# A change to a kernel

A Trainium2 kernel in raw Bass. Each change is traced through the code before it is run; then its result is given, and at the end why.

## The inputs

From the reference program:

~~~python
D_MODEL = 1024
BATCH = 1
SEQ = 128
DEPTH = 2
DEC_BATCH = 1
DEC_SEQ = 256
PAST_LEN = 128
GRID_W = 64
N_EVEN = (DEPTH + 1) // 2
N_ODD = DEPTH // 2
EPS = 1e-6
GLA_HEADS = 4
GLA_DK = D_MODEL // 16
GLA_DV = D_MODEL // 8
GLA_RANK = 16
GLA_CHUNK = 64
GLA_GATE_TAU = 16.0
GMLP_GROUPS = 4
GMLP_DIM = D_MODEL // 8
GMLP_CHUNK = 128
ATT_HEADS = 8
ATT_KV_HEADS = 2
HEAD_DIM = D_MODEL // ATT_HEADS
Q_BLOCK = 128
ROPE_THETA = 10000.0
MOE_GROUPS = 4
MOE_PER_GROUP = 8
N_EXPERTS = MOE_GROUPS * MOE_PER_GROUP
MOE_TOPK = 2
D_EXPERT = D_MODEL // 4
GLA_QK_W = GLA_HEADS * GLA_DK
GLA_V_W = GLA_HEADS * GLA_DV
GMLP_W = GMLP_GROUPS * GMLP_DIM
EVEN_SPLITS = (GLA_QK_W, 2 * GLA_QK_W, 2 * GLA_QK_W + GLA_V_W, 2 * GLA_QK_W + 2 * GLA_V_W,
               2 * GLA_QK_W + 2 * GLA_V_W + GLA_RANK, 2 * GLA_QK_W + 2 * GLA_V_W + 2 * GLA_RANK,
               2 * GLA_QK_W + 2 * GLA_V_W + 2 * GLA_RANK + GMLP_W)
EVEN_MIX = GLA_V_W + GMLP_W
ATT_Q_W = ATT_HEADS * HEAD_DIM
~~~

The reference program's inputs, by name, type and shape:

~~~text
x_prompt: float32 [1, 128, 1024]
x_sample: float32 [1, 256, 1024]
state_gla: float32 [1, 1, 2, 4, 64, 128]
cache_k: float32 [1, 1, 128, 2, 128]
cache_v: float32 [1, 1, 128, 2, 128]
c: float32 [1, 1024]
c_ctx: float32 [1024]
w_mod: float32 [2, 1024, 6144]
b_mod: float32 [2, 6144]
norm1_g: float32 [2, 1024]
norm2_g: float32 [2, 1024]
w_in_even: float32 [1, 1024, 2592]
w_gate_up: float32 [1, 2, 16, 256]
b_gate_up: float32 [1, 2, 256]
gla_norm_g: float32 [1, 128]
w_spatial: float32 [1, 4, 128, 128]
b_spatial: float32 [1, 4, 128]
w_out_even: float32 [1, 1024, 1024]
w_in_odd: float32 [1, 1024, 1536]
q_norm_g: float32 [1, 128]
k_norm_g: float32 [1, 128]
w_out_odd: float32 [1, 1024, 1024]
w_router_group: float32 [2, 1024, 4]
b_router_group: float32 [2, 4]
w_router_expert: float32 [2, 1024, 32]
b_router_expert: float32 [2, 32]
w_exp_gate: float32 [2, 32, 1024, 256]
w_exp_up: float32 [2, 32, 1024, 256]
w_exp_down: float32 [2, 32, 256, 1024]
final_norm_g: float32 [1024]
~~~

## The kernel

This version passes the check below. Parts that the changes do not touch are left out, as marked.

~~~python
from contextlib import ExitStack
import numpy as np
import concourse.bass as bass
from concourse import mybir
P = 128
D = 1024
KC = D // P
NB = 3
T = NB * P
EPS = 1e-6
COLS = 512
RING = 6
# ... lines 13 to 16 left out
GROUPS = 4
ATT_HEADS, KV_HEADS, HD = 8, 2, 128
N_EXP, PER_GROUP, MOE_GROUPS = 32, 8, 4
F_EXP = D // 4
PAIRS = N_EXP // 2
SLOTS = 32
HEAVY, LIGHT = 6, 10
PASSES = 2 * HEAVY + LIGHT
IN_TURN = [True, True] + [False, True] * (HEAVY - 2) + [False] * (LIGHT - HEAVY + 2)
PASS_LIST = [(place, part, heavy) for place, heavy in enumerate(IN_TURN) for part in range(1 + heavy)]
# ... lines 27 to 33 stand in the diff
AX = mybir.AxisListType
F32 = mybir.dt.float32
U32 = mybir.dt.uint32
# ... lines 37 to 39 left out
def shape_constants():
# ... lines 41 to 55 left out
    row = (t // GRID_W).astype(np.float32)[:, None] * inv
# ... lines 57 to 59 left out
    rope = np.ascontiguousarray(rope.reshape(2, P, 2, HD // 2).transpose(1, 0, 2, 3))
# ... lines 61 to 67 stand in the diff
        "k_dest": np.concatenate([np.broadcast_to(1.0 + i[:, None, None] + (T * np.arange(2))[None, :, None] + (P * np.arange(NB))[None, None, :],
# ... lines 69 to 71 left out
MOD_GROUPS = {
# ... lines 73 to 81 left out
    "norm_3": [(1, 5)],
# ... lines 83 to 89 stand in the diff
BACK_BANKS = (6, 3, 7, 5, 6, 3)
X_BANKS = (0, 1)
EVEN_PLAN = ["v0", 0, "v1", "wst", 1, "v2", 2, "g0", 3, "g1", 4, "g2", 5, "part", "vg0", 6, "sum", "vg1", 7, "vg2", "u0", "kdt", "u1", "states"]
def mods(group):
    start = 0
    for name, chunks in MOD_GROUPS.items():
        if name == group:
            return range(start, start + len(chunks))
        start += len(chunks)
# ... lines 99 to 103 left out
    first = of("front") + [("even_in", 0)]
# ... lines 105 to 110 left out
    second = of("norm_2") + [("odd_in", n) for n in range(3)] + of("attention") + [("odd_out", n) for n in range(2)] + of("norm_3")
    return first, second
FIRST, SECOND = weight_chunks()
# ... lines 114 to 130 left out
def build(nc, d, outs):
    ctx = ExitStack()
    sems = {}
    def S(name):
        if name not in sems:
            sems[name] = ctx.enter_context(nc.semaphore(name))
        return sems[name]
    address = {}
    def sb(name, cols, dt=F32, parts=P):
        address[name] = (nc.sbuf_base + 31) // 32 * 32
        return ctx.enter_context(nc.sbuf_tensor(name, [parts, cols], dt))
    with ctx:
# ... lines 143 to 146 left out
        gs_t = sb("shift_scale", 4 * D)
        gt_t = sb("gate_rows", 2 * D)
# ... lines 149 to 155 stand in the diff
        mod_bias = sb("mod_bias", COLS, F32R, parts=64)
# ... lines 157 to 159 left out
        psum = ctx.enter_context(nc.psum_tensor("psum", [P, 8, 512], F32))
        mod_rows = nc.dram_tensor("mod_rows", (2, 6, 2, D), F32, kind="Internal").ap()
        h_rows = [nc.dram_tensor(f"h_rows_{l}", (T, D), F32, kind="Internal").ap() for l in range(2)]
        X = x_t[:, :].rearrange("p (b n) -> p b n", b=NB)
        H = h_t[:, :].rearrange("p (b n) -> p b n", b=NB)
        HT = ht_t[:, :].rearrange("p (b k t) -> p b k t", b=NB, k=KC)
        GS = gs_t[:, :].rearrange("p (a s n) -> p a s n", a=2, s=2)
        GT = gt_t[:, :].rearrange("p (s n) -> p s n", s=2)
        RC = ring[:, :].rearrange("p (r k n) -> p r k n", r=RING, k=KC)
        RG = ring[:, :].rearrange("p (r e k n) -> p r e k n", r=RING, e=2, k=KC)
        RD = ring[:, :].rearrange("p (r e k n) -> p r e k n", r=RING, e=2, k=2)
        RS = ring[:, :].rearrange("p (r e n) -> p r e n", r=RING, e=2)
        def bank(b):
            return psum[:, b, :]
# ... lines 174 to 192 left out
        dest, unused = dest_unused[:, 0:6], dest_unused[:, 6:7]
# ... lines 194 to 247 left out
        PT = vg_(1536, "p (k n) -> p k n", k=3)
        OT = HT
        vx = View(ar)
        XT = vx(KC * 2 * SLOTS, "p (e k s) -> p e k s", e=2, k=KC)
        HTS = [vx(4 * SLOTS, "p (k s) -> p k s", k=2) for _ in range(2)]
        vx(256)
        XS = [vx(D) for _ in range(2)]
# ... lines 255 to 258 left out
            tile = rounded(name, "arena", vx.at, cols)
# ... lines 260 to 263 left out
        in_slot = vx(6 * P, "p (i s) -> p i s", i=6)
# ... lines 265 to 267 left out
        UPD_M = [vx(512) for _ in range(2)]
        key_add, key, rank, larger, light = vx(PAIRS), vx(PAIRS), vx(PAIRS), vx(PAIRS), vx(PAIRS)
        order = vx(PAIRS)
        LG = vx(NB * 36, "p (b n) -> p b n", b=NB)
        g_max, g_idx, g_sum, g_prob = vx(3), vx(3), vx(3), vx(3)
        g_tmp = vx(12, "p (b n) -> p b n", b=NB)
        e_mask = vx(NB * 32, "p (b n) -> p b n", b=NB)
        top_v = vx(NB * 8, "p (b n) -> p b n", b=NB)
        top_i = vx(NB * 8, "p (b n) -> p b n", b=NB)
        top_f = vx(NB * 2, "p (b n) -> p b n", b=NB)
        gates = vx(6, "p (j b) -> p j b", j=2)
        oh = [vx(NB * 32, "p (b n) -> p b n", b=NB) for _ in range(2)]
        rival = vx(NB * 2, "p (b n) -> p b n", b=NB)
# ... lines 281 to 283 left out
        ef, odd, slot_p, slot_c = vx(6), vx(6), vx(6), vx(6)
        rank_t, heavy_base, light_at, place_a, place_b = (vx(6) for _ in range(5))
        turn, turn_tmp = vx(PAIRS), vx(PAIRS)
        n_max, n_light, n_rounds, n_tmp, n_tmp2 = vx(1), vx(1), vx(1), vx(5), vx(5)
        rounds = vx(1)
# ... lines 289 to 297 stand in the diff
        token = [vx(2) for _ in range(2)]
        ACC = ht_t[:, :].rearrange("p (b n) -> p b n", b=NB)
# ... lines 300 to 336 left out
        def _(sp):
# ... lines 338 to 349 left out
            for j in range(len(FIRST)):
                if j == 2 * FRONT + 1:
                    for r in (0, 32):
                        sp.dma_start(bias_raw[r:r + 24, :], d["b_mod"].rearrange("l (n c) -> (l n) c", c=COLS)).then_inc(S("mod_small"), 16)
                        for part in range(2):
                            gains = d[("norm1_g", "norm2_g")[part]].rearrange("l (h c) -> (l h) c", c=COLS)
                            sp.dma_start(bias_raw[r + 24 + 4 * part:r + 28 + 4 * part, :], gains).then_inc(S("mod_small"), 16)
# ... lines 357 to 362 stand in the diff
                        before_first(3 * u + a)
# ... lines 364 to 369 stand in the diff
                        of_pair = sp.value_load(order[0:1, bass.ds(place, 1)].bitcast(U32), min_val=0, max_val=PAIRS - 1)
                        used = sp.snap(i * 2 + (u - 1))
                        sp.wait_ge(S(f"moe{l}_gate_up_used"), used)
# ... lines 373 to 395 left out
        def _(pool):
            def load(dst, src, sem):
                pool.dma_start(dst, src).then_inc(S(sem), 16)
            def load_rows(u, part, dst, sem):
                n = dst.shape[1]
                l = u // 2
                src = mod_rows[l, 3 * (u % 2) + part[0]:3 * (u % 2) + part[1]].rearrange("a s n -> (a s n)")
                pool.dma_start(dst, src.rearrange("(o n) -> o n", o=1).broadcast_to([P, n])).then_inc(S(sem), 16)
# ... lines 404 to 465 left out
            def experts(l):
                u = 2 * l + 1
                def M(name):
                    return S(f"moe{l}_{name}")
# ... lines 470 to 473 left out
                pool.memset(oh_sum[:, NB, :], 0.0).then_inc(S("rows_cleared"), 1)
                for v in range(2):
# ... lines 476 to 521 stand in the diff
            load(CK, d["cache_k"][0, 0].rearrange("t g n -> t (g n)"), "odd_small")
# ... lines 523 to 533 left out
            load_rows(3, (0, 2), gs_t[:, :], "rows_in")
# ... lines 535 to 541 stand in the diff
                pool.dma_start(dst, H[:, b, :]).then_inc(S("stored"), 16)
            pool.wait_ge(S("stored"), 16 * 9)
        @block.tensor
        def _(pe):
# ... lines 546 to 600 left out
            def mod_sum(i):
                l, part = MODS[i]
                bias = 12 * l + 2 * part
                gain = 24 + 4 * (part // 3) + 2 * l
                pe.wait_ge(S("mod_part_sb"), i + 1)
                gain_bank, to = MOD_BANKS[group_of(i)]
                parts = rest_buffers(i)[0]
                if i == FRONT:
                    pe.wait_ge(S("bias_ready"), 2)
                else:
                    pe.wait_ge(S("rest_row_ready"), i - FRONT)
                if scaled(i):
                    pe.matmul(psum[0:4, gain_bank, :], pick_bias[:, 2 * gain:2 * gain + 4], mod_bias[:, :], start=True, stop=True)
                pe.matmul(psum[0:4, to, :], pick[:, 0:4], parts, start=True, stop=False)
                pe.matmul(psum[0:4, to, :], pick_bias[:, 2 * bias:2 * bias + 4], mod_bias[:, :], start=False, stop=True).then_inc(S("mod_sum_ps"), 1)
# ... lines 616 to 781 left out
            def experts(l):
                u = 2 * l + 1
                def M(name):
                    return S(f"moe{l}_{name}")
# ... lines 786 to 798 left out
                logits(2).then_inc(S("routing_ps"), 1)
# ... lines 800 to 807 stand in the diff
                                   start=False, stop=(a == NB - 1))
                mm.then_inc(S("routing_ps"), 1)
# ... lines 810 to 827 stand in the diff
                            t = pe.transpose(psum[:, n, SLOTS * k:SLOTS * (k + 1)], XS[v][side, k:D:KC], ident[side, side])
                    t.then_inc(M("x_ps"), 1)
# ... lines 830 to 844 left out
                def one_pass(r, p):
                    q = r * PASSES + p
                    v = p % 2
                    place, part, heavy = PASS_LIST[p]
                    u = place % 2
                    new_weights = part == 0
# ... lines 851 to 863 stand in the diff
                                to = 2 * SLOTS * (1 - a) + SLOTS * e
                                mm = pe.matmul(psum[to:to + SLOTS, 2, 0:256], XT[:, e, k, :], RG[:, 3 * u + a, e, k, :],
                                               start=(k == 0), stop=(k == KC - 1))
# ... lines 867 to 874 stand in the diff
                    pe.sem_inc(S("pe_waited"), 1)
# ... lines 876 to 882 left out
                    for k in range(2):
                        for n in range(2):
                            for e in range(2):
                                to = 2 * SLOTS * n + SLOTS * e
                                mm = pe.matmul(psum[to:to + SLOTS, 4, :], HTS[v][:, k, SLOTS * e:SLOTS * (e + 1)],
# ... lines 888 to 892 left out
# ... lines 893 to 900 stand in the diff
                        one_pass(r, p)
                last = R * PASSES - 1
# ... lines 903 to 905 left out
            last = experts(0)
# ... lines 907 to 1007 left out
        def _(act):
            def norm_block(u, b):
                for n in range(2):
                    if u == 0:
                        act.wait_ge(S("x_loaded"), 32)
                    else:
                        act.wait_ge(S("x_updated"), 2 * NB * (u - 1) + 2 * b + n + 1)
                    cols = slice(n * 512, (n + 1) * 512)
                    a = act.activation(H[:, b, cols], X[:, b, cols], ACT.Square, scale=D ** -0.5, accum_out=ss[:, 2 * b + n:2 * b + n + 1])
                a.then_inc(S("squares"), 1)
                inverse_root(f"norm_{u}_{b}", ms[:, b:b + 1], rs[:, b:b + 1])
# ... lines 1019 to 1022 left out
            def mod_part_copy(i):
                act.wait_ge(S("mod_part_ps"), 2 * i + 2)
                act.copy(rest_buffers(i)[0], bank(MOD_BANKS[group_of(i)][0])).then_inc(S("mod_part_sb"), 1)
            def mod_row_copy(i):
                part_bank, sum_bank = MOD_BANKS[group_of(i)]
                _, rows, gains = rest_buffers(i)
                act.wait_ge(S("mod_sum_ps"), i - FRONT + 1)
                if scaled(i):
                    act.copy(gains, psum[0:4, part_bank, :])
                    act.activation(rows, psum[0:4, sum_bank, :], ACT.Identity, bias=1.0).then_inc(S("rest_row_ready"), 1)
                else:
                    act.copy(rows, psum[0:4, sum_bank, :]).then_inc(S("rest_row_ready"), 1)
            def mod_copies(chunks):
                for i in chunks:
                    mod_part_copy(i)
                    mod_row_copy(i)
# ... lines 1039 to 1135 left out
            def experts(l):
                u = 2 * l + 1
                def M(name):
                    return S(f"moe{l}_{name}")
# ... lines 1140 to 1149 left out
                mod_part_copy(mods(f"norm_{u}")[0])
# ... lines 1151 to 1162 stand in the diff
                def one_pass(r, p):
                    q = r * PASSES + p
                    v = p % 2
                    place, part, heavy = PASS_LIST[p]
                    last_of_pair = part == int(heavy)
                    act.wait_ge(M("gate_up"), q + 1)
                    if last_of_pair:
                        act.sem_inc(M("gate_up_used"), 1)
                    act.wait_ge(M("hidden"), q + 1)
                    act.activation(SGM[v], psum[2 * SLOTS:4 * SLOTS, 2, 0:256], ACT.Silu).then_inc(M("gated"), 1)
                    x_copy(q + 1)
                    act.wait_ge(M("token_looked_up"), q * 2 + 2)
                    act.wait_ge(M("back_ps"), q * 6 + 12)
                    act.wait_ge(M("down"), q + 3)
                    if last_of_pair:
# ... lines 1178 to 1184 stand in the diff
                        one_pass(r, p)
            experts(0)
            gate, gain = mods("norm_2")
# ... lines 1188 to 1241 left out
        def _(dve):
            links = [0]
            def link(ins):
                links[0] += 1
                ins.then_inc(S("dve_links"), 1)
                dve.wait_ge(S("dve_links"), links[0])
# ... lines 1248 to 1258 left out
            def norm_block(u, b):
                norm_root(u, b)
                norm_apply(u, b)
            def norm_apply(u, b):
                root = rs[:, b:b + 1]
# ... lines 1264 to 1270 stand in the diff
                s = min(b, 1)
                for n in range(2):
                    cols = slice(n * 512, (n + 1) * 512)
                    link(dve.scalar_tensor_tensor(H[:, b, cols], X[:, b, cols], root, GS[:, 1, s, cols], ALU.mult, ALU.mult))
                    dve.tensor_tensor(H[:, b, cols], H[:, b, cols], GS[:, 0, s, cols], ALU.add).then_inc(S("h_ready"), 1)
            def ht_low(u, b, at):
# ... lines 1277 to 1283 stand in the diff
                    dve.wait_ge(S(ps), c + 1)
                    link(dve.tensor_tensor(buf[n], bank(OUT_BANKS[u][c]), GT[:, min(b, 1), cols], ALU.mult))
                    dve.tensor_tensor(X[:, b, cols], X[:, b, cols], buf[n], ALU.add).then_inc(S("x_updated"), 1)
# ... lines 1287 to 1436 left out
            def experts(l):
                u = 2 * l + 1
                def M(name):
                    return S(f"moe{l}_{name}")
# ... lines 1441 to 1443 left out
                dve.sem_inc(M("y_low"), 2)
                dve.sem_inc(M("to_token"), 1)
                dve.sem_inc(M("added"), 6)
# ... lines 1447 to 1453 stand in the diff
                four = iota[:, 0:4].rearrange("p (o n) -> p o n", o=1).broadcast_to([P, NB, 4])
# ... lines 1455 to 1473 left out
                for j in range(2):
# ... lines 1475 to 1485 stand in the diff
                link(a)
# ... lines 1487 to 1490 left out
                shape = [P, 6, 11]
# ... lines 1492 to 1497 left out
                def along(v, n):
# ... lines 1499 to 1510 stand in the diff
                link(dve.scalar_tensor_tensor(key, larger, 32.0, key_add, ALU.mult, ALU.add))
# ... lines 1512 to 1514 left out
                def along_cols(v):
# ... lines 1516 to 1521 stand in the diff
                    two = oh[j].rearrange("p b (n e) -> p b n e", e=2)
# ... lines 1523 to 1533 left out
                link(dve.scalar_tensor_tensor(place_b, h32, float(PASSES), place_b, ALU.mult, ALU.add))
# ... lines 1535 to 1574 stand in the diff
                link(dve.scalar_tensor_tensor(turn, turn, 0.0, turn_tmp, ALU.max, ALU.subtract))
# ... lines 1576 to 1580 left out
                dve.tensor_copy(order.bitcast(U32), key).then_inc(S("rounds_ready"), 1)
                def add_half(q, c):
                    b, n = divmod(c, 2)
# ... lines 1584 to 1599 stand in the diff
                                              ALU.add, ALU.is_equal)
                    a.then_inc(M("to_token"), 1)
# ... lines 1602 to 1608 stand in the diff
                    dve.wait_ge(M("added"), q * 6 + 6)
                    for c in range(2):
                        add_half(q - 1, c)
                    dve.wait_ge(M("hidden_ps"), q + 3)
                    dve.wait_ge(M("down"), q + 1)
                    dve.tensor_copy(HTS[v].rearrange("p k s -> p (k s)"), psum[:, 2, 256:256 + 4 * SLOTS]).then_inc(M("hidden_t"), 1)
                    for c in range(2, 6):
# ... lines 1616 to 1647 stand in the diff
                heads_ = KV_HEADS if n == 2 else 4
# ... lines 1649 to 1712 left out
~~~

## The check

Each version is built for the chip and then run in the instruction-level simulator with its race detector on. The run must end, and the outputs must be finite and agree with the reference within bounds. A version can fail by a data race, a semaphore race, a deadlock, NaN or inf, wrong values, a read of memory that it has not written, or a refusal by the build. The simulator fills memory that was never written with NaN and refuses most reads of bytes that still belong to an earlier tile. The race detector takes semaphore waits and drains, with what follows from them, as order. Queue order serves between TensorE's matmuls and transposes, except in the row-tile case below; on another engine it does not order a compute instruction's write after an earlier compute instruction's read, whatever the distance. It also counts as data races, when nothing orders them, two engines on one PSUM bank and 32-partition quadrant, reads included; two matmuls from different row tiles of one tiling mode into one bank and quadrant; and two Pool instructions in which different Q7 cores both read or both write the same 16 partitions, the cores being counted from each operand's start partition. A wait on an engine's compute instruction covers its earlier compute instructions. Most reads of SBUF or PSUM bytes last written under another tensor's name are refused, padding included.

## Change 1, to the kernel above

~~~diff
--- before.py
+++ after.py
@@ -27,7 +27,7 @@
 MAX_ROUNDS = T // (2 * SLOTS)
 GRID_W = 64
 BIG = 1e30
-PLACES = MAX_ROUNDS * PASSES + 4
+PLACES = PASSES + 3
 NOWHERE = 4096.0
 ALU = mybir.AluOpType
 ACT = mybir.ActivationFunctionType
@@ -61,7 +61,7 @@
     return {
         "k_ident": np.eye(P, dtype=np.float32),
         "k_before": (i[:, None] < i[None, :]).astype(np.float32),
-        "k_iota": np.broadcast_to(np.arange(PLACES, dtype=np.float32), (P, PLACES)).copy(),
+        "k_iota": np.broadcast_to(np.arange(P, dtype=np.float32), (P, P)).copy(),
         "k_masks": masks,
         "k_pick": pick,
         "k_rope": rope,
@@ -83,7 +83,7 @@
 }
 MODS = [m for group in MOD_GROUPS.values() for m in group]
 FRONT = len(MOD_GROUPS["front"])
-MOD_BANKS = {"even": (4, 4), "gate": (0, 1), "scale": (2, 3), "norm_1": (5, 3), "router": (2, 3), "places": (2, 3), "norm_2": (2, 7),
+MOD_BANKS = {"even": (4, 4), "gate": (0, 1), "scale": (2, 3), "norm_1": (5, 3), "router": (2, 3), "places": (4, 3), "norm_2": (2, 7),
              "attention": (2, 3), "norm_3": (0, 1)}
 OUT_BANKS = {0: (5, 6, 3, 7, 4, 0), 2: (6, 7, 0, 1, 2, 3)}
 ROUTER_TURN_BANK = {1: 1, 3: 4}
@@ -149,7 +149,7 @@
         ar = sb("arena", 11264)
         ident = sb("ident", P)
         before = sb("before", P)
-        iota = sb("iota", PLACES)
+        iota = sb("iota", P)
         masks = sb("masks", len(LEVELS) * P, U8)
         ones = sb("ones", P)
         pick = sb("pick", 4 + 2 * 32)
@@ -289,9 +289,11 @@
         in_pair = vx(12 * PLACES, "p (i f c) -> p i f c", i=6, f=2)
         wide_tmp = in_pair.rearrange("p i f c -> p (i f c)")
         oh_count = [wide_tmp[:, j * 96:(j + 1) * 96].rearrange("p (b n) -> p b n", b=NB) for j in range(2)]
-        against = wide_tmp[:, 0:PAIRS * PAIRS].rearrange("p (a n) -> p a n", a=PAIRS)
-        in_first = vx(24, "p (i c) -> p i c", i=6)
-        first_row, first_tmp = vx(4), vx(4)
+        against = vx(PAIRS * PAIRS, "p (a n) -> p a n", a=PAIRS)
+        in_first = vx(18, "p (i c) -> p i c", i=6)
+        first_row, first_tmp = vx(2), vx(2)
+        hot_6 = vx(6 * 2 * SLOTS, "p (i s) -> p i s", i=6)
+        first_hot = vx(NB * P, "p (b s) -> p b s", b=NB)
         tab_tmp = vx(PLACES)
         tab = vx(3 * PLACES, "p (f c) -> p f c", f=3)
         from_row = [vx(1) for _ in range(2)]
@@ -357,6 +359,9 @@
                 if j >= RING:
                     used_up(sp, j - RING)
                 load_chunk(j)
+            def load_rows(n, part, dst, sem):
+                src = mod_rows[n // 2, 3 * (n % 2) + part[0]:3 * (n % 2) + part[1]].rearrange("a s n -> (a s n)")
+                sp.dma_start(dst, src.rearrange("(o n) -> o n", o=1).broadcast_to([P, dst.shape[1]])).then_inc(S(sem), 16)
             def experts(l, before_first):
                 for u in range(2):
                     for a in range(3):
@@ -364,6 +369,11 @@
                         load_experts(l, a, u, 3 * u + a)
                 R = rounds_of(sp, l)
                 sp.wait_ge(S("rounds_ready"), 2 * l + 2)
+                last_stored = mods("places")[0] if l == 0 else mods("norm_3")[0]
+                sp.wait_ge(S("rest_stored"), 32 * (last_stored - FRONT + 1))
+                load_rows(2 * l + 1, (2, 3), gt_t[:, :], "moe_gate_in")
+                if l == 0:
+                    load_rows(2, (0, 2), gs_t[:, :], "moe_gate_in")
                 with sp.Fori(1, R * (PAIRS // 2)) as i:
                     for u in range(2):
                         place = sp.snap((i * 2 + u) % PAIRS)
@@ -476,46 +486,49 @@
                     pool.memset(XS[v], 0.0).then_inc(S("rows_cleared"), 1)
                 for dst in (Y_HI, Y_LO, to_token[1]):
                     pool.memset(dst.bitcast(F32), 0.0).then_inc(S("rows_cleared"), 1)
+                pool.memset(first_hot, 0.0).then_inc(S("rows_cleared"), 1)
                 store_rest(f"norm_{u}")
                 if l == 0:
                     store_rest("router")
-                def column(q):
-                    return tab[:, 1:2, bass.ds(q, 1)]
                 def one(v):
                     return v.rearrange("p (f o) -> p f o", o=1)
-                def gather(q, v, static=False):
-                    row = one(first_row[:, q:q + 1]) if static else column(q)
+                def gather(q, row, v):
                     pool.tensor_copy(one(from_row[v][:, 0:1].bitcast(U32)), row).then_inc(M("row_looked_up"), 1)
                     pool.wait_ge(M("row_looked_up"), q + 1)
                     pool.sem_inc(S("pool_waited"), 1)
                     pool.indirect_dma_start(XS[v], None, h_rows[l], bass.IndirectOffsetOnAxis(ap=from_row[v][:, 0:1].bitcast(U32), axis=0),
                                             bounds_check=T - 1, oob_is_err=False).then_inc(M(f"gathered_{v}"), 16)
-                def one_pass(q, v, static=False):
-                    pool.wait_ge(M("x_ps"), q + 1)
-                    pool.sem_inc(S("pool_waited"), 1)
-                    gather(q + 2, v, static)
-                pool.wait_ge(S("rows_cleared"), 7 * l + 6)
+                pool.sem_inc(M("row_looked_up"), 1)
+                pool.wait_ge(S("rows_cleared"), 8 * l + 7)
                 pool.wait_ge(S("h_stored"), 16 * NB * (l + 1))
-                pool.wait_ge(S("table_ready"), 2 * l + 1)
-                for q in range(2):
-                    gather(q, q, static=True)
-                pool.wait_ge(S("routing_ps"), 4 * l + 1)
+                pool.wait_ge(S("routing_sb"), 5 * l + 5)
+                for q in range(1, 3):
+                    if q == 2:
+                        pool.wait_ge(M("x_ps"), 1)
+                    gather(q, one(first_row[:, q - 1:q]), q % 2)
+                pool.wait_ge(S("routing_ps"), 5 * l + 1)
                 pool.memset(ht_t[:, :], 0.0).then_inc(S("rows_cleared"), 1)
                 if l == 0:
                     store_rest("places")
-                for v in range(2):
-                    one_pass(v, v, static=True)
-                load_rows(u, (2, 3), gt_t[:, :], "gate_in")
-                if l == 0:
-                    load_rows(2, (0, 2), gs_t[:, :], "rows_in")
-                pool.wait_ge(S("table_ready"), 2 * l + 2)
                 R = rounds_of(pool, l)
-                with pool.Fori(1, R * (PASSES // 2)) as i:
-                    for v in range(2):
-                        one_pass(i * 2 + v, v)
-                for v in range(2):
-                    pool.wait_ge(M(f"gathered_{v}"), R * (8 * PASSES) + 16)
+                with pool.Fori(0, R) as r:
+                    pool.wait_ge(M("table"), r + 1)
+                    for p in range(PASSES):
+                        q = r * PASSES + p
+                        pool.wait_ge(M("x_ps"), q + 2)
+                        pool.sem_inc(S("pool_waited"), 1)
+                        gather(q + 3, tab[:, 1:2, p + 3:p + 4], (p + 1) % 2)
+                pool.wait_ge(M("gathered_0"), R * (8 * PASSES) + 16)
+                pool.wait_ge(M("gathered_1"), R * (8 * PASSES) + 16)
                 pool.sem_inc(S("pool_waited"), 1)
+                if l == 1:
+                    load(GS[:, 0, 0, :], d["final_norm_g"].rearrange("(o n) -> o n", o=1).broadcast_to([P, D]), "rows_in")
+                last = R * PASSES - 1
+                for c in range(2, 6):
+                    b, n = divmod(c, 2)
+                    cols = slice(n * 512, (n + 1) * 512)
+                    pool.wait_ge(M("added"), last * 6 + (13 + c))
+                    pool.tensor_tensor(X[:, b, cols], X[:, b, cols], UPD_M[n], ALU.add).then_inc(S("x_updated"), 1)
             experts(0)
             store_rest("norm_2")
             pool.wait_ge(S("x_updated"), 2 * NB * 2)
@@ -535,7 +548,6 @@
             load_router(1)
             pool.wait_ge(S("stored"), 16 * 6)
             experts(1)
-            load(GS[:, 0, 0, :], d["final_norm_g"].rearrange("(o n) -> o n", o=1).broadcast_to([P, D]), "rows_in")
             for b in range(NB):
                 pool.wait_ge(S("h_ready"), 2 * NB * 4 + b + 1)
                 dst = outs["y_prompt"][0] if b == 0 else outs["y_sample"][0, (b - 1) * P:b * P]
@@ -800,8 +812,8 @@
                 mod_sum(mods(f"norm_{u}")[0])
                 if l == 0:
                     mod_products(mods("router")[0])
-                pe.wait_ge(S("rows_cleared"), 7 * l + 6)
-                pe.wait_ge(S("routing_sb"), 3 * l + 1)
+                pe.wait_ge(S("rows_cleared"), 8 * l + 7)
+                pe.wait_ge(S("routing_sb"), 5 * l + 1)
                 pe.matmul(psum[:, 6, 0:4 * 32], before[:, :], oh_sum, start=True, stop=False)
                 for a in range(NB):
                     mm = pe.matmul(psum[:, 6, (a + 1) * 32:4 * 32], ones[:, :], oh_sum[:, a:a + 1, :].broadcast_to([P, NB - a, 32]),
@@ -810,18 +822,23 @@
                 if l == 0:
                     mod_sum(mods("router")[0])
                     mod_products(mods("places")[0])
-                pe.wait_ge(S("routing_sb"), 3 * l + 2)
+                pe.wait_ge(S("rest_row_ready"), mods(f"norm_{u}")[0] - FRONT + 1)
+                def first_rows(n):
+                    for b in range(NB):
+                        mm = pe.matmul(bank(X_BANKS[n]), first_hot[:, b, :], H[:, b, n * 512:(n + 1) * 512], start=(b == 0), stop=(b == NB - 1))
+                    mm.then_inc(S("routing_ps"), 1)
+                pe.wait_ge(S("routing_sb"), 5 * l + 3)
+                first_rows(0)
+                pe.wait_ge(S("routing_sb"), 5 * l + 4)
                 for i in range(6):
-                    mm = pe.matmul(psum[:, 5, 0:4], in_slot[:, i, :], in_first[:, i, :], start=(i == 0), stop=(i == 5))
+                    mm = pe.matmul(psum[:, 5, 0:2], in_slot[:, i, :], in_first[:, i, 1:3], start=(i == 0), stop=(i == 5))
                 mm.then_inc(S("routing_ps"), 1)
-                if l == 0:
-                    mod_sum(mods("places")[0])
-                pe.wait_ge(S("routing_sb"), 3 * l + 3)
-                for i in range(6):
-                    mm = pe.matmul(psum[:, 7, 0:2 * PLACES], in_slot[:, i, :], in_pair[:, i], start=(i == 0), stop=(i == 5))
-                mm.then_inc(S("routing_ps"), 1)
-                def turn_rows(q, v):
-                    pe.wait_ge(M(f"gathered_{v}"), (q - v) * 8 + 16)
+                first_rows(1)
+                def turn_rows(q, v, first=False):
+                    if first:
+                        pe.wait_ge(S("first_rows_in"), 2 * (l + 1))
+                    else:
+                        pe.wait_ge(M(f"gathered_{v}"), q * 8 + 8 * v)
                     pe.sem_inc(S("pe_waited"), 1)
                     for k in range(KC):
                         for n, side in zip(X_BANKS, (slice(0, SLOTS), slice(3 * SLOTS, 4 * SLOTS))):
@@ -851,13 +868,16 @@
                     def weights_in(a):
                         slot = 3 * u + a
                         pe.wait_ge(S(f"{('first', 'second')[l]}_in_{slot}"), (r * PAIRS + (place - u)) * 8 + 16 + landed[slot])
+                    if p == 0:
+                        pe.wait_ge(M("in_table"), r * 7 + 1)
+                        for i in range(6):
+                            mm = pe.matmul(psum[:, 7, 0:2 * PLACES], in_slot[:, i, :], in_pair[:, i], start=(i == 0), stop=(i == 5))
+                        mm.then_inc(M("table_ps"), 1)
                     if new_weights:
                         weights_in(0)
                         weights_in(1)
                     pe.wait_ge(M("x_sb"), q + 1)
                     pe.wait_ge(M("hidden"), q + 2)
-                    if l == 0 and p == 0:
-                        pe.wait_ge(S("rest_row_ready"), mods("places")[0] - FRONT + 1)
                     for k in range(KC):
                         for a in range(2):
                             for e in range(2):
@@ -867,8 +887,10 @@
                     mm.then_inc(M("gate_up"), 1)
                     turn_rows(q + 1, 1 - v)
                     if p == 0:
-                        pe.wait_ge(S("table_ready"), 2 * l + 2)
-                        pe.wait_ge(S("rows_cleared"), 7 * l + 7)
+                        pe.wait_ge(M("table"), r + 1)
+                        pe.wait_ge(S("rows_cleared"), 8 * l + 8)
+                        if l == 0:
+                            pe.wait_ge(S("rest_row_ready"), mods("places")[0] - FRONT + 1)
                     results_of(q - 1)
                     combine(q - 1, 1 - v, range(0, 2))
                     pe.wait_ge(M("hidden"), q + 3)
@@ -893,8 +915,9 @@
                 pe.sem_inc(M("back_ps"), 6)
                 pe.sem_inc(M("hidden_ps"), 2)
                 pe.sem_inc(M("down"), 2)
-                pe.wait_ge(S("rest_row_ready"), mods(f"norm_{u}")[0] - FRONT + 1)
-                turn_rows(0, 0)
+                turn_rows(0, 0, first=True)
+                if l == 0:
+                    mod_sum(mods("places")[0])
                 R = rounds_of(pe, l)
                 with pe.Fori(0, R) as r:
                     for p in range(PASSES):
@@ -1151,12 +1174,12 @@
                 ht_block(u, 2, both=False)
                 store_rows(2)
                 mod_row_copy(mods(f"norm_{u}")[0])
-                act.wait_ge(S("router_sub"), l + 1)
+                act.wait_ge(S("routing_sb"), 5 * l + 2)
                 act.activation(g_tmp, g_tmp, ACT.Exp)
                 act.activation(rival[:, :, 0:1], rival[:, :, 1:2], ACT.Exp).then_inc(S("router_exp"), 1)
                 if l == 0:
                     mod_copies(mods("router"))
-                    mod_copies(mods("places"))
+                    mod_part_copy(mods("places")[0])
                 def x_copy(q):
                     act.wait_ge(M("x_ps"), q + 1)
                     act.copy(XT.rearrange("p e k s -> p e (k s)"), psum[:, X_BANKS[0]:X_BANKS[1] + 1, 0:KC * SLOTS]).then_inc(M("x_sb"), 1)
@@ -1178,7 +1201,11 @@
                         act.sem_inc(M("down_used"), 1)
                     act.activation(Y_HI, bank(4), ACT.Copy, scale=token[v][:, 1:2]).then_inc(M("y_top"), 1)
                 act.sem_inc(M("y_top"), 2)
+                act.wait_ge(S("routing_ps"), 5 * l + 3)
+                act.copy(XS[0][:, 0:512], bank(X_BANKS[0])).then_inc(S("first_rows_in"), 1)
                 x_copy(0)
+                if l == 0:
+                    mod_row_copy(mods("places")[0])
                 R = rounds_of(act, l)
                 with act.Fori(0, R) as r:
                     for p in range(PASSES):
@@ -1264,7 +1291,10 @@
                 if u == 0:
                     dve.tensor_scalar(H[:, b, :], X[:, b, :], root, None, ALU.mult).then_inc(S("h_ready"), 2)
                     return
-                dve.wait_ge(S("rows_in"), 16 * u)
+                if u == 2:
+                    dve.wait_ge(S("moe_gate_in"), 32)
+                else:
+                    dve.wait_ge(S("rows_in"), 16 * (u if u == 1 else u - 1))
                 if u == 4:
                     dve.scalar_tensor_tensor(H[:, b, :], X[:, b, :], root, GS[:, 0, 0, :], ALU.mult, ALU.mult).then_inc(S("h_ready"), 1)
                     return
@@ -1277,7 +1307,7 @@
                 dve.wait_ge(S("turned"), 6 * TURNS.index(u) + 2 * b + 2)
                 dve.tensor_copy(HT[:, b, 4:8, :], bank(at).rearrange("p (k t) -> p k t", k=4)).then_inc(S("ht_low"), 1)
             def update(u, ps, buf):
-                dve.wait_ge(S("gate_in"), 16 * (u + 1))
+                dve.wait_ge(S("gate_in"), 8 * (u + 2))
                 for c in range(6):
                     b, n = divmod(c, 2)
                     cols = slice(n * 512, (n + 1) * 512)
@@ -1447,7 +1477,7 @@
                 iota16 = iota[:, 0:PAIRS]
                 link(dve.tensor_scalar(key_add, iota16, -65536.0, 2 * 65536.0, ALU.mult, ALU.add))
                 link(dve.scalar_tensor_tensor(key_add, key_add, 0.0, iota16, ALU.max, ALU.subtract))
-                dve.wait_ge(S("routing_ps"), 4 * l + 1)
+                dve.wait_ge(S("routing_ps"), 5 * l + 1)
                 link(dve.tensor_copy(LG.rearrange("p b n -> p (b n)"), psum[:, 7, 0:NB * 36]))
                 link(dve.tensor_reduce(g_max, LG[:, :, 0:4], AX.X, ALU.max))
                 link(dve.tensor_tensor(g_tmp, LG[:, :, 0:4], wide(g_max, 4), ALU.is_equal))
@@ -1475,11 +1505,19 @@
                     a = dve.tensor_tensor(oh[j], all32, top_f[:, :, j:j + 1].broadcast_to([P, NB, 32]), ALU.is_equal)
                 link(a)
                 dve.tensor_tensor(oh_sum[:, 0:NB, :], oh[0], oh[1], ALU.add).then_inc(S("routing_sb"), 1)
-                dve.tensor_tensor(rival[:, :, 1:2], top_v[:, :, 1:2], top_v[:, :, 0:1], ALU.subtract).then_inc(S("router_sub"), 1)
+                dve.tensor_tensor(rival[:, :, 1:2], top_v[:, :, 1:2], top_v[:, :, 0:1], ALU.subtract).then_inc(S("routing_sb"), 1)
                 link(dve.tensor_scalar(top_i.bitcast(U32), top_i.bitcast(U32), 1, None, ALU.logical_shift_right))
                 link(dve.tensor_copy(ef.rearrange("p (j b) -> p b j", j=2), top_i[:, :, 0:2].bitcast(U32)))
                 link(dve.scalar_tensor_tensor(odd.rearrange("p (j b) -> p b j", j=2), ef.rearrange("p (j b) -> p b j", j=2), -2.0, top_f, ALU.mult, ALU.add))
-                dve.wait_ge(S("routing_ps"), 4 * l + 2)
+                dve.wait_ge(S("router_exp"), l + 1)
+                link(dve.tensor_reduce(g_sum, g_tmp, AX.X, ALU.add))
+                link(dve.reciprocal(g_prob, g_sum))
+                e1 = rival[:, :, 0]
+                link(dve.tensor_scalar(g_sum, e1, 1.0, None, ALU.add))
+                link(dve.reciprocal(g_sum, g_sum))
+                link(dve.tensor_tensor(gates[:, 0, :], g_sum, g_prob, ALU.mult))
+                link(dve.tensor_tensor(gates[:, 1, :], gates[:, 0, :], e1, ALU.mult))
+                dve.wait_ge(S("routing_ps"), 5 * l + 2)
                 count = psum[:, 6, 0:NB * 32].rearrange("p (b n) -> p b n", b=NB)
                 for j in range(2):
                     a = dve.tensor_tensor(oh_count[j], oh[j], count, ALU.mult)
@@ -1499,12 +1537,14 @@
                     return v.rearrange("p (i n) -> p i n", n=1).broadcast_to([P, 6, n])
                 def across(n):
                     return iota[:, 0:n].rearrange("p (i n) -> p i n", i=1).broadcast_to([P, 6, n])
-                sides = [P, 6, 2, 2 * SLOTS]
-                dve.tensor_tensor(in_slot.rearrange("p i (e n) -> p i e n", e=2),
-                                  iota[:, 0:2 * SLOTS].rearrange("p (i e n) -> p i e n", i=1, e=1).broadcast_to(sides),
-                                  slot_p.rearrange("p (i e n) -> p i e n", e=1, n=1).broadcast_to(sides), ALU.is_equal)
-                link(dve.tensor_tensor(in_first, across(4), along(slot_c, 4), ALU.is_equal))
-                dve.tensor_tensor(in_first, in_first, along(dest, 4), ALU.mult).then_inc(S("routing_sb"), 1)
+                link(dve.tensor_tensor(in_first, across(3), along(slot_c, 3), ALU.is_equal))
+                link(dve.tensor_tensor(in_slot[:, :, 0:2 * SLOTS], across(2 * SLOTS), along(slot_p, 2 * SLOTS), ALU.is_equal))
+                link(dve.tensor_tensor(hot_6, in_slot[:, :, 0:2 * SLOTS], in_first[:, :, 0:1].broadcast_to([P, 6, 2 * SLOTS]), ALU.mult))
+                dve.wait_ge(S("rows_cleared"), 8 * l + 7)
+                halves = [hot_6[:, NB * j:NB * (j + 1), :].rearrange("p b (e s) -> p b e s", e=2) for j in range(2)]
+                dve.tensor_tensor(first_hot.rearrange("p b (e s) -> p b e s", e=4)[:, :, 0:4:3, :], halves[0], halves[1], ALU.add).then_inc(S("routing_sb"), 1)
+                dve.tensor_tensor(in_slot[:, :, 2 * SLOTS:P], across(2 * SLOTS), along(slot_p, 2 * SLOTS), ALU.is_equal)
+                dve.tensor_tensor(in_first[:, :, 1:3], in_first[:, :, 1:3], along(dest, 2), ALU.mult).then_inc(S("routing_sb"), 1)
                 total = psum[:, 6, NB * 32:4 * 32]
                 dve.tensor_reduce(larger, total.rearrange("p (a e) -> p a e", e=2), AX.X, ALU.max)
                 link(dve.tensor_reduce(i64, passed[:, :, 1:11:2], AX.X, ALU.add))
@@ -1516,6 +1556,23 @@
                     return v.rearrange("p (a n) -> p a n", a=1).broadcast_to(square)
                 link(dve.tensor_tensor(against, along_cols(key), along_rows(key), ALU.is_gt))
                 link(dve.tensor_reduce(rank, against, AX.X, ALU.add))
+                dve.tensor_reduce(n_max, total, AX.X, ALU.max)
+                link(dve.scalar_tensor_tensor(light, rank, float(HEAVY), larger, ALU.is_ge, ALU.mult))
+                link(dve.tensor_reduce(n_light, light, AX.X, ALU.max))
+                more = iota[:, 1:MAX_ROUNDS]
+                dve.scalar_tensor_tensor(n_tmp, n_max.broadcast_to([P, MAX_ROUNDS - 1]), 0.5 / SLOTS, more, ALU.mult, ALU.is_gt)
+                link(dve.scalar_tensor_tensor(n_tmp2, n_light.broadcast_to([P, MAX_ROUNDS - 1]), 1.0 / SLOTS, more, ALU.mult, ALU.is_gt))
+                link(dve.tensor_tensor(n_tmp, n_tmp, n_tmp2, ALU.max))
+                link(dve.tensor_reduce(n_rounds, n_tmp, AX.X, ALU.add))
+                dve.tensor_copy(rounds.bitcast(U32), n_rounds).then_inc(S("rounds_ready"), 1)
+                dve.wait_ge(S("routing_ps"), 5 * l + 4)
+                found = psum[:, 5, 0:2]
+                link(dve.tensor_scalar(first_tmp, found, 0.0, NOWHERE, ALU.is_equal, ALU.mult))
+                link(dve.scalar_tensor_tensor(first_row, found, -1.0, first_tmp, ALU.add, ALU.add))
+                link(dve.tensor_scalar(first_tmp, first_row, float(T), float(-T), ALU.is_ge, ALU.mult))
+                dve.scalar_tensor_tensor(first_row, first_row, unused, first_tmp, ALU.max, ALU.add).then_inc(S("routing_sb"), 1)
+                dve.wait_ge(S("routing_ps"), 5 * l + 5)
+                dve.tensor_copy(XS[0][:, 512:D], bank(X_BANKS[1])).then_inc(S("first_rows_in"), 1)
                 of_pairs = [P, NB, PAIRS, 2]
                 ranks = rank.rearrange("p (b n e) -> p b n e", b=1, e=1).broadcast_to(of_pairs)
                 for j in range(2):
@@ -1535,40 +1592,24 @@
                 link(dve.tensor_tensor(place_a, place_a, place_b, ALU.subtract))
                 link(dve.scalar_tensor_tensor(place_a, rank_t, float(HEAVY), place_a, ALU.is_lt, ALU.mult))
                 link(dve.tensor_tensor(slot_c, place_a, place_b, ALU.add))
-                dve.wait_ge(S("router_exp"), l + 1)
-                link(dve.tensor_reduce(g_sum, g_tmp, AX.X, ALU.add))
-                link(dve.reciprocal(g_prob, g_sum))
-                e1 = rival[:, :, 0]
-                link(dve.tensor_scalar(g_sum, e1, 1.0, None, ALU.add))
-                link(dve.reciprocal(g_sum, g_sum))
-                link(dve.tensor_tensor(gates[:, 0, :], g_sum, g_prob, ALU.mult))
-                link(dve.tensor_tensor(gates[:, 1, :], gates[:, 0, :], e1, ALU.mult))
-                dve.wait_ge(S("routing_ps"), 4 * l + 3)
-                found = psum[:, 5, 0:4]
-                link(dve.tensor_scalar(first_tmp, found, 0.0, NOWHERE, ALU.is_equal, ALU.mult))
-                link(dve.scalar_tensor_tensor(first_row, found, -1.0, first_tmp, ALU.add, ALU.add))
-                link(dve.tensor_scalar(first_tmp, first_row, float(T), float(-T), ALU.is_ge, ALU.mult))
-                dve.scalar_tensor_tensor(first_row, first_row, unused, first_tmp, ALU.max, ALU.add).then_inc(S("table_ready"), 1)
-                link(dve.tensor_tensor(in_pair[:, :, 0, :], across(PLACES), along(slot_c, PLACES), ALU.is_equal))
-                link(dve.tensor_tensor(in_pair[:, :, 1, :], in_pair[:, :, 0, :], along(gates.rearrange("p j b -> p (j b)"), PLACES), ALU.mult))
-                dve.tensor_tensor(in_pair[:, :, 0, :], in_pair[:, :, 0, :], along(dest, PLACES), ALU.mult).then_inc(S("routing_sb"), 1)
-                dve.tensor_reduce(n_max, total, AX.X, ALU.max)
-                link(dve.scalar_tensor_tensor(light, rank, float(HEAVY), larger, ALU.is_ge, ALU.mult))
-                link(dve.tensor_reduce(n_light, light, AX.X, ALU.max))
-                more = iota[:, 1:MAX_ROUNDS]
-                dve.scalar_tensor_tensor(n_tmp, n_max.broadcast_to([P, MAX_ROUNDS - 1]), 0.5 / SLOTS, more, ALU.mult, ALU.is_gt)
-                link(dve.scalar_tensor_tensor(n_tmp2, n_light.broadcast_to([P, MAX_ROUNDS - 1]), 1.0 / SLOTS, more, ALU.mult, ALU.is_gt))
-                link(dve.tensor_tensor(n_tmp, n_tmp, n_tmp2, ALU.max))
-                link(dve.tensor_reduce(n_rounds, n_tmp, AX.X, ALU.add))
-                dve.tensor_copy(rounds.bitcast(U32), n_rounds).then_inc(S("rounds_ready"), 1)
-                dve.wait_ge(S("routing_ps"), 4 * l + 4)
-                found = psum[:, 7, 0:PLACES]
-                dve.tensor_copy(tab[:, 2, :], psum[:, 7, PLACES:2 * PLACES])
-                link(dve.tensor_scalar(tab_tmp, found, 0.0, NOWHERE, ALU.is_equal, ALU.mult))
-                link(dve.scalar_tensor_tensor(tab[:, 1, :], found, -1.0, tab_tmp, ALU.add, ALU.add))
-                link(dve.tensor_scalar(tab_tmp, tab[:, 1, :], float(T), float(-T), ALU.is_ge, ALU.mult))
-                dve.tensor_tensor(tab[:, 0, :], tab[:, 1, :], tab_tmp, ALU.add)
-                dve.scalar_tensor_tensor(tab[:, 1, :], tab[:, 1, :], unused, tab_tmp, ALU.max, ALU.add).then_inc(S("table_ready"), 1)
+                def again(r, k, ins):
+                    ins.then_inc(M("in_table"), 1)
+                    dve.wait_ge(M("in_table"), r * 7 + (1 + k))
+                def operands(first, second):
+                    first(dve.tensor_tensor(in_pair[:, :, 0, :], across(PLACES), along(slot_c, PLACES), ALU.is_equal))
+                    second(dve.tensor_tensor(in_pair[:, :, 1, :], in_pair[:, :, 0, :], along(gates.rearrange("p j b -> p (j b)"), PLACES), ALU.mult))
+                    dve.tensor_tensor(in_pair[:, :, 0, :], in_pair[:, :, 0, :], along(dest, PLACES), ALU.mult).then_inc(M("in_table"), 1)
+                def table(r):
+                    dve.wait_ge(M("table_ps"), r + 1)
+                    dve.wait_ge(M("row_looked_up"), r * PASSES + 3)
+                    found = psum[:, 7, 0:PLACES]
+                    dve.tensor_copy(tab[:, 2, :], psum[:, 7, PLACES:2 * PLACES])
+                    again(r, 1, dve.tensor_scalar(tab_tmp, found, 0.0, NOWHERE, ALU.is_equal, ALU.mult))
+                    again(r, 2, dve.scalar_tensor_tensor(tab[:, 1, :], found, -1.0, tab_tmp, ALU.add, ALU.add))
+                    again(r, 3, dve.tensor_scalar(tab_tmp, tab[:, 1, :], float(T), float(-T), ALU.is_ge, ALU.mult))
+                    dve.tensor_tensor(tab[:, 0, :], tab[:, 1, :], tab_tmp, ALU.add)
+                    dve.scalar_tensor_tensor(tab[:, 1, :], tab[:, 1, :], unused, tab_tmp, ALU.max, ALU.add).then_inc(M("table"), 1)
+                operands(link, link)
                 dve.tensor_scalar(turn, rank, 2.0, -1.0, ALU.mult, ALU.add)
                 link(dve.tensor_scalar(turn_tmp, rank, 2.0, float(2 - 2 * HEAVY), ALU.mult, ALU.add))
                 link(dve.tensor_tensor(turn_tmp, turn_tmp, rank, ALU.min))
@@ -1584,16 +1625,16 @@
                     dve.wait_ge(M("back_ps"), q * 6 + (13 + c))
                     acc = ACC[:, b, n * 512:(n + 1) * 512]
                     dve.tensor_tensor(acc, acc, bank(BACK_BANKS[c]), ALU.add).then_inc(M("added"), 1)
-                def column(field, q):
-                    return tab[:, field:field + 1, bass.ds(q, 1)]
+                def column(field, p):
+                    return tab[:, field:field + 1, p:p + 1]
                 def one(v):
                     return v.rearrange("p (f o) -> p f o", o=1)
-                def lookup(q, v):
+                def lookup(q, p, v):
                     dve.wait_ge(M("back_ps"), q * 6 + 6)
                     dve.wait_ge(M("y_top"), q + 1)
                     dve.wait_ge(M("y_low"), q + 1)
-                    dve.tensor_copy(one(token[v][:, 0:1]), column(0, q)).then_inc(M("token_looked_up"), 1)
-                    dve.tensor_copy(one(token[v][:, 1:2]), column(2, q)).then_inc(M("token_looked_up"), 1)
+                    dve.tensor_copy(one(token[v][:, 0:1]), column(0, p)).then_inc(M("token_looked_up"), 1)
+                    dve.tensor_copy(one(token[v][:, 1:2]), column(2, p)).then_inc(M("token_looked_up"), 1)
                     dve.wait_ge(M("token_looked_up"), q * 2 + 2)
                     for b in range(NB):
                         a = dve.tensor_scalar(to_token[v][:, b * P:(b + 1) * P], iota[:, 0:P], float(b * P), token[v][:, 0:1],
@@ -1602,7 +1643,10 @@
                 def one_pass(r, p):
                     q = r * PASSES + p
                     v = p % 2
-                    lookup(q, v)
+                    if p == 0:
+                        table(r)
+                        dve.wait_ge(M("table"), r + 1)
+                    lookup(q, p, v)
                     dve.wait_ge(M("gated"), q + 1)
                     dve.wait_ge(M("hidden_ps"), q + 1)
                     dve.tensor_tensor(HID[v], SGM[v], psum[0:2 * SLOTS, 2, 0:256], ALU.mult).then_inc(M("hidden"), 1)
@@ -1616,32 +1660,39 @@
                         add_half(q - 1, c)
                     dve.wait_ge(M("y_top"), q + 3)
                     dve.scalar_tensor_tensor(Y_LO, bank(4), token[v][:, 1:2], Y_HI, ALU.mult, ALU.subtract).then_inc(M("y_low"), 1)
-                dve.wait_ge(S("table_ready"), 2 * l + 2)
-                dve.wait_ge(S("rows_cleared"), 7 * (l + 1))
+                dve.wait_ge(S("rows_cleared"), 8 * (l + 1))
                 R = rounds_of(dve, l)
                 with dve.Fori(0, R) as r:
                     for p in range(PASSES):
                         one_pass(r, p)
+                    again(r, 4, dve.tensor_scalar(slot_c, slot_c, float(-PASSES), None, ALU.add))
+                    operands(lambda ins: again(r, 5, ins), lambda ins: again(r, 6, ins))
                 last = R * PASSES - 1
                 dve.wait_ge(M("added"), last * 6 + 12)
-                dve.wait_ge(S("gate_in"), 16 * (u + 1))
-                def update_block(b):
-                    dve.wait_ge(M("added"), last * 6 + (14 + 2 * b))
+                dve.wait_ge(S("moe_gate_in"), 16 * (l + 2))
+                def update_first():
+                    dve.wait_ge(M("added"), last * 6 + 14)
                     for n in range(2):
                         cols = slice(n * 512, (n + 1) * 512)
-                        link(dve.tensor_tensor(UPD_M[n], ACC[:, b, cols], GT[:, min(b, 1), cols], ALU.mult))
-                        dve.tensor_tensor(X[:, b, cols], X[:, b, cols], UPD_M[n], ALU.add).then_inc(S("x_updated"), 1)
+                        link(dve.tensor_tensor(UPD_M[n], ACC[:, 0, cols], GT[:, 0, cols], ALU.mult))
+                        dve.tensor_tensor(X[:, 0, cols], X[:, 0, cols], UPD_M[n], ALU.add).then_inc(S("x_updated"), 1)
+                def gated_sum(b):
+                    for n in range(2):
+                        cols = slice(n * 512, (n + 1) * 512)
+                        c = 2 * b + n
+                        found = bank(BACK_BANKS[c])
+                        dve.wait_ge(M("back_ps"), last * 6 + (13 + c))
+                        link(dve.tensor_tensor(found, ACC[:, b, cols], found, ALU.add))
+                        dve.wait_ge(S("x_updated"), 2 * NB * u + c - 1)
+                        dve.tensor_tensor(UPD_M[n], found, GT[:, 1, cols], ALU.mult).then_inc(M("added"), 1)
                 add_half(last, 0)
                 add_half(last, 1)
-                update_block(0)
-                add_half(last, 2)
-                add_half(last, 3)
+                update_first()
+                gated_sum(1)
                 norm_block(u + 1, 0)
-                add_half(last, 4)
-                add_half(last, 5)
-                for b in (1, 2):
-                    update_block(b)
-                    norm_block(u + 1, b)
+                gated_sum(2)
+                norm_block(u + 1, 1)
+                norm_block(u + 1, 2)
             experts(0)
             dve.wait_ge(S("odd_small"), 16 * 5)
             for n in range(3):
~~~

### Trace

1. Inventory, in diff order.
- `PLACES` 136 to 25. `k_iota` and `iota` become 128 columns. `places` mods move to banks (4, 3).
- Arena: `in_pair` shrinks, `against` gets its own bytes, `in_first` is 18 columns; new `hot_6` and `first_hot`.
- SP: `load_rows` onto `moe_gate_in`, behind `rest_stored`.
- Pool: `first_hot` memset, gathers from q=1, a loop per round, and X adds at the tail.
- PE: `first_rows`, a table matmul per round, and `rows_cleared`/`routing_*` renumbered.
- ACT: a copy into `XS[0]`, and the `places` row copy later. DVE: renumbered waits, `table(r)`, `operands`, `gated_sum`.

2. Space and indices. The affected part was 12*136+24+8+136+408 = 2208 columns. It is now 300+256+18+4+384+384+25+75 = 1446, so it shrinks. `oh_count` reaches column 192 of `wide_tmp`'s 300. `iota` is sliced at most to 128 in printed lines. The table matmul writes 50 columns of bank 7. The largest column read is p+3 = 24, inside 25.

3. Are the per-layer counters consistent? `routing_ps`: logits 1, counts 2, `first_rows(0)` 3, first-row lookup 4, `first_rows(1)` 5. `routing_sb`: `oh_sum` 1, `rival` 2, `first_hot` 3, `in_first` 4, `first_row` 5. `rows_cleared`: 1+2+3+1 = 7, then `ht_t` 8. The waits use 5l+k, 8l+7 and 8l+8, which match at l=0 and l=1.

4. Pass 0 rows. DVE waits `rows_cleared` 8l+7, then fills groups 0 and 3 (`0:4:3`) of `first_hot`; groups 1 and 2 stay zero from the memset. Both operands have shape [128,3,2,32]. PE reads after `routing_sb` 5l+3, which covers DVE's H too. ACT copies bank 0 after `routing_ps` 5l+3, DVE copies bank 1 after 5l+5, and each increments `first_rows_in`. `turn_rows(0, 0, first=True)` needs both: 2, then 4. So neither `XS[0]` nor banks 0 and 1 are touched too early. `XS[0]`'s memset precedes through PE's `rows_cleared` wait.
Could bank 0 or 1 still be read by ACT at l=1, where `norm_3` uses (0, 1)? The moved wait `rest_row_ready ... norm_{u}` stands before `first_rows`, which closes it.

5. Gathers. `row_looked_up` starts at 1; q=1 gives 2 and q=2 gives 3, against `q + 1`. `turn_rows` waits q*8+8v: q=1 16 on `gathered_1`, q=2 16 on `gathered_0`, q=3 32. The round's p=21 gathers q+3=24 from column 24 after `x_ps` 23, which is turn 22, made in PE's pass 21. Each parity has 11R+1 gathers, or 176R+16, equal to the final waits. Gather q=2 overwrites `XS[0]` only after `x_ps` 1. `from_row[v]` is reused behind `x_ps`, whose turn waited for that slot's previous gather.

6. Table per round. `in_table`: 1 after the first `operands`; in round 0 `again` 1..3 wait 2, 3, 4, and 4..6 wait 5, 6, 7; the last increment gives 8 = 7*1+1, PE's wait for round 1. `slot_c` drops by 22, so columns 22..24 of one round are 0..2 of the next. Can DVE overwrite `tab` too early? `row_looked_up` r*22+3 covers Pool's lookups; DVE's own reads were closed by `token_looked_up`. `in_pair` is rewritten after `table_ps` has been met.
Bank 7 is also `BACK_BANKS[2]`. In round 1 PE writes it after `in_table` 8, behind DVE's add of pass 20's result. Combine returns there only after `pe.wait_ge(M("table"), r+1)`, after DVE read the table.

7. Deadlock around the table? DVE's `table(0)` needs PE's matmul and Pool's `row_looked_up` 3; Pool needs `x_ps` 1; PE has done turn 0. In pass 0 PE makes turn 1 before waiting for `table`. At round 1 PE waits for DVE's pass 21, whose waits (`hidden_ps` q+3, `y_top` q+3, `back_ps`) are all met by PE's and ACT's pass 21. No cycle.

8. `places` in banks 4 and 3. Its product goes to bank 4 and is copied by ACT before `x_copy(0)`. Pass 0 writes banks 2, 0 and 1 and the table in 7 while the row copy may read 4 and 3; `results_of` and `combine` follow the `rest_row_ready` wait. `mod_sum` follows `router`'s row copy through `rest_row_ready` i-FRONT.

9. Rows loads. SP waits `rounds_ready` 2l+2, after DVE's earlier reads of GT and GS. `moe_gate_in` is 32 after l=0 and 48 after l=1; waits are 16*(l+2) and 32 for u=2. The `rows_in` waits are 16, 32, 48 for u=1, 3, 4; `gate_in` is 16 for u=0 and 32 for u=2. All match the loads left. The increments of `rest_stored` are left out, so 32 per chunk cannot be confirmed. Pool's `places` store needs no later SP weight: the first six expert chunks are issued before this wait.

10. Moved routing maths: the `gates` chain waits `router_exp`, which ACT posts after `routing_sb` 5l+2; PE's counts need only 5l+1. The `n_max` read of bank 6 precedes `table`, which guards combine into bank 6.

11. Tail. `added` is last*6+12 after the loop and +14 after two `add_half`. `gated_sum` posts 15..18; Pool waits 13+c = 15, 16, 17, 18. `found` has one PSUM input and an fp32 PSUM output, legal by the Trainium skill's PSUM page; Pool's add touches SBUF only. The increment sits on the last reader of each bank.
`UPD_M` reuse: c=2 waits `x_updated` 6u+1, c=3 6u+2, c=4 6u+3 (Pool's c=2), c=5 6u+4. All are right.

12. Is `x_updated`, now raised by DVE and Pool, a semaphore race? Pool's first increment follows `added` 15, posted by a DVE instruction behind both DVE X updates, and a wait covers earlier ones. The order is fixed: DVE 2, then Pool 4. DVE's next increments come only in the following unit, after norms that need all six.
X blocks 1 and 2 are now Pool's. ACT's squares wait for `x_updated`; DVE's `norm_root` is left out, yet it needs ACT's squares, so the order is transitive if it waits for them.

13. Tail deadlock? `gated_sum(2)` follows `norm_block(u + 1, 0)`, needing ACT's block 0 squares, which need 6u+2, DVE's own. Pool's c=2 and c=3 need only `gated_sum(1)`. `store_rest("norm_2")` now waits behind Pool's adds, and whether ACT needs it earlier is left out.

14. Weighing. No printed line gives a fault. The riskiest new access is Pool writing X with a second engine raising `x_updated`, closed by `pool.wait_ge(M("added"), last * 6 + (13 + c))`. The remaining doubt is unseen waits: `rest_stored`, `norm_root`, and the arena bytes beneath `first_hot`. The forecast is a pass.

Verdict before the run: it passes the check (chance of passing: 73 in 100).

### Result

The version passed the check.

## Why change 1 passed

A near version failed with a data race:

~~~text
RaceCondition: Single-core race (core 0)
WRITE(arena) without proper synchronization with prior op READ(arena) which is PE instruction #615, but this WRITE is only synchronized with PE instructions through #611. The current op is SDMA packets on SWDGE queue 0 (qPoolDynamic) engines 0,1,2,3,4,5,6,7,8,9,10,11,12,13,14,15 (#46 on engine 0).
Prior Instruction I-1832 :  PE Matmult out=[dt.float32@psum_set:[[4096, 128], [1, 32]]] in=[dt.float32@ident_set:[[128, 32], [1, 32]], dt.float32@arena_set+1024:[[11264, 32], [8, 128]]] start_tensor_calc=True stop_tensor_calc=True is_transpose=True tile_size=(32, 128) tile_position=(0, 0) 
[cut]
~~~

From that version to this one:

~~~diff
--- before.py
+++ after.py
@@ -504,4 +504,6 @@
                 pool.wait_ge(S("routing_sb"), 5 * l + 5)
                 for q in range(1, 3):
+                    if q == 2:
+                        pool.wait_ge(M("x_ps"), 1)
                     gather(q, one(first_row[:, q - 1:q]), q % 2)
                 pool.wait_ge(S("routing_ps"), 5 * l + 1)
@@ -1644,4 +1646,5 @@
                     if p == 0:
                         table(r)
+                        dve.wait_ge(M("table"), r + 1)
                     lookup(q, p, v)
                     dve.wait_ge(M("gated"), q + 1)
~~~

The easiest place to break is the hand-off of `XS[0]`. Turn 0, `turn_rows(0, 0, first=True)`, transposes the first rows out of it, and the gather for q = 2 refills it, since `q % 2` is 0. Pool's earlier wait, `pool.wait_ge(S("routing_sb"), 5 * l + 5)`, reaches PE only through DVE's `routing_ps` 5l+4, the increment of the six lookup matmuls. After those PE issues three matmuls in `first_rows(1)` and then the transposes.

The near version's message fits this count. Its write is ordered after PE #611 only, and the read is #615, a transpose from arena +1024, four later. The printed `vx` calls put 512 + 256 + 256 = 1024 columns before `XS[0]`, so this is k = 0 of `XS[0]`, against the q = 2 gather. `if q == 2:` with `pool.wait_ge(M("x_ps"), 1)` makes the gather wait for all of turn 0. The rule is the check's, and the message applies it: only semaphore waits and drains, with what follows from them, order a DMA write after another engine's read.

The other differing line, `dve.wait_ge(M("table"), r + 1)`, orders DVE's lookups of `tab` after its own writes. The Trainium skill's VectorE page says the drain does not make a same-engine read-after-write safe. That the near version would also fail there is likely, not run.

On a chip. No chip run of this version is shown, and a pass in the simulator leaves that open.

The trace in hindsight. The forecast was right. Step 5 decided it: "Gather q=2 overwrites `XS[0]` only after x_ps 1" is the order that the near version lacked. The recounts agree: 11R+1 gathers per parity, `in_table` 8 for round 1, `added` 15 to 18, and 2208 columns down to 1446.

Step 6 left one gap. It covered overwriting `tab` but not DVE's reads after its own table writes, which `dve.wait_ge(M("table"), r + 1)` closes.

Left-out lines carried part of step 9 (`rest_stored`), step 12 (`norm_root`) and step 13 (`store_rest("norm_2")`). The pass settles these, and the arena bytes under `first_hot`, for the simulated run only.

To carry over. When a prologue fills a double buffer by a new path, check that the first DMA into each slot waits for the last read of the rows put there, and follow each existing wait to the exact instruction it covers. When a table is rebuilt inside a loop, check that the engine that writes it also waits before reading it.
